# A change to a kernel

A Trainium2 kernel in raw Bass. Each change is traced through the code before it is run; then its result is given, and at the end why.

## The inputs

From the reference program:

~~~python
D_MODEL = 1024
BATCH = 1
SEQ = 256
DEPTH = 2
GRID_W = 64
CTX_LEN = 256
N_MIXERS = 2
POOL_WINDOWS = (2, 4, 8, 16)
POOL_GROUP = D_MODEL // len(POOL_WINDOWS)
DN_HEADS = 8
DN_DK = D_MODEL // DN_HEADS
DN_DV = D_MODEL // DN_HEADS
DN_CONV = 5
DN_CHUNK = 64
DN_HK = DN_HEADS * DN_DK
DN_HV = DN_HEADS * DN_DV
DN_PROJ = 2 * DN_HK + 2 * DN_HV + 4 * DN_HEADS
N_GROUPS = 4
EXPERTS_PER_GROUP = 4
N_EXPERTS = N_GROUPS * EXPERTS_PER_GROUP
TOP_K = 2
D_EXPERT = D_MODEL // 4
DEEPNORM_ALPHA = (2.0 * DEPTH) ** 0.25
DEEPNORM_BETA = (8.0 * DEPTH) ** -0.25
LN_EPS = 1e-5
N_POOL_LAYERS = (DEPTH + 1) // 2
N_DN_LAYERS = DEPTH // 2
kernel_name = "hybrid_pool_deltanet_moe_prefix_dit"
~~~

The reference program's inputs, by name, type and shape:

~~~text
x: float32 [1, 256, 1024]
c: float32 [1, 1024]
ctx: float32 [1, 256, 1024]
c_ctx: float32 [1024]
w_mod: float32 [2, 1024, 6144]
b_mod: float32 [2, 6144]
ln_g: float32 [2, 2, 1024]
ln_b: float32 [2, 2, 1024]
pool_w: float32 [1, 4, 256, 256]
pool_scale: float32 [1, 1024]
dn_w_in: float32 [1, 1024, 4128]
dn_conv: float32 [1, 5, 3072]
dn_a_log: float32 [1, 2, 8]
dn_dt_bias: float32 [1, 2, 8]
dn_norm: float32 [1, 128]
dn_w_out: float32 [1, 1024, 1024]
w_router: float32 [1024, 16]
b_router: float32 [16]
w_gate: float32 [2, 16, 1024, 256]
w_up: float32 [2, 16, 1024, 256]
w_down: float32 [2, 16, 256, 1024]
~~~

## The kernel

This version passes the check below. Parts that the changes do not touch are left out, as marked.

~~~python
import math
from contextlib import ExitStack
import concourse.bass as bass
from concourse import mybir
F32 = mybir.dt.float32
I32 = mybir.dt.int32
ALU = mybir.AluOpType
ACT = mybir.ActivationFunctionType
AXX = mybir.AxisListType.X
P = 128
D = 1024
KD = D // P
SEQ = 256
CTX = 256
GRID_W = 64
DEPTH = 2
HALF = P // 2
MT = SEQ // HALF
XT = SEQ // P
N_GROUPS = 4
PER_GROUP = 4
N_EXPERTS = N_GROUPS * PER_GROUP
FE = D // 4
FC = FE // P
WINDOWS = (2, 4, 8, 16)
NW = len(WINDOWS)
PG = D // NW
HEADS = 8
TAPS = 5
ALPHA = (2.0 * DEPTH) ** 0.25
LN_EPS = 1e-5
L2_EPS = 1e-6
BANK = 512
NCH = 6 * D // BANK
SHIFT1, SCALE1, GATE1, SHIFT2, SCALE2, GATE2 = range(6)
CONV_ROWS = TAPS * 3 * D // P
C_IDENT, C_ONES, C_UPPER, C_UPPER_IN, C_LOWER_IN, C_IOTA = 0, 1, 2, 3, 4, 5
C_NEG_F, C_NEG_B = 9, 10
C_LEVEL_F, C_LEVEL_B = 11, 18
N_CONST = 25
LEVELS = 7
def declare(nc, ctx):
# ... lines 43 to 45 left out
    def sb(name, shape, dt=F32):
        return ctx.enter_context(nc.sbuf_tensor(name, shape, dt))
# ... lines 48 to 52 left out
    m.bias = sb("mod_bias", [P, 3, BANK])
# ... lines 54 to 60 left out
    m.ps = ctx.enter_context(nc.psum_tensor("banks", [P, 8, BANK], F32))
# ... lines 62 to 68 left out
    v.ones = c[:, C_ONES * P:(C_ONES + 1) * P]
# ... lines 70 to 100 left out
    v.key = s[:, 576:592]
# ... lines 102 to 114 left out
    def __init__(self, n, tiles, x_tiles):
        self.n, self.tiles, self.x_tiles = n, tiles, x_tiles
        self.tag = f"moe{n}_"
        self.h_base = n * MT
def build(nc, in_x, in_c, in_ctx, in_c_ctx, in_w_mod, in_b_mod,
# ... lines 120 to 123 left out
    with ExitStack() as ctx:
# ... lines 125 to 127 left out
        def s(name):
            if name not in sems:
                sems[name] = ctx.enter_context(nc.semaphore(name))
            return sems[name]
        L0 = Layer(0, MT, tuple(range(MT)))
        L1 = Layer(1, XT, (0, 2))
        LN_BASE = {"ln0a_": 0, "ln0b_": MT, "ln1a_": 2 * MT, "ln1b_": 2 * MT + XT}
        H_BASE = {"ln0a_": 0, "ln1a_": MT}
        block = ctx.enter_context(nc.Block())
        def mod_vec(which):
            return m.mod[:, which * D:(which + 1) * D]
# ... lines 139 to 151 left out
        def pe_mod(pe, i, lhs, first):
            for j in range(3):
                pe.wait_ge(s(f"mod_w{j}"), 16 * i + 16)
                if not first:
                    pe.wait_ge(s("mod_copied"), 3 * i + j - 2)
                for k in range(KD):
                    mm = pe.matmul(m.ps[:, j, :], lhs(i, j)[:, k, :], v.mod_ring[j][:, k, :],
                                   start=(k == 0), stop=(k == KD - 1))
                mm.then_inc(s("mod_mm"), 1)
        def act_mod(act, i, layer):
            for j in range(3):
                n = 3 * (i - 4 * layer) + j
                act.wait_ge(s("mod_mm"), 3 * i + j + 1)
                act.copy(m.mod[:, bass.ds(n * BANK, BANK)], m.ps[:, j, :]).then_inc(s("mod_copied"), 1)
        def pool_mod(pool, i, layer):
            for j in range(3):
                n = 3 * (i - 4 * layer) + j
                pool.wait_ge(s("mod_copied"), 3 * i + j + 1)
                pool.wait_ge(s(f"mod_b{j}"), 16 * i + 16)
                dst = m.mod[:, bass.ds(n * BANK, BANK)]
                pool.tensor_tensor(dst, dst, m.bias[:, j, :], ALU.add).then_inc(s("mod_biased"), 1)
        def dve_norm(dve, tag, n, xt, y, y_wait, gate, mod_next, ln_wait):
            b = n % 2
# ... lines 175 to 202 left out
        def dve_modulate(dve, tag, n, xt, ht, which):
            c = LN_BASE[tag] + n
            dve.wait_ge(s("ln_x"), c + 1)
            h = m.h[:, ht, :]
            hc = H_BASE[tag] + n
            dve.scalar_tensor_tensor(out=h, in0=mod_vec(which[1]), scalar=1.0, in1=m.x[:, xt, :],
                                     op0=ALU.add, op1=ALU.mult).then_inc(s("ln_h_scaled"), 1)
            dve.wait_ge(s("ln_h_scaled"), hc + 1)
            dve.tensor_tensor(h, h, mod_vec(which[0]), ALU.add).then_inc(s("ln_h"), 1)
        def act_norm(act, tag, n, xt):
            b = n % 2
            c = LN_BASE[tag] + n
            act.wait_ge(s("ln_var"), c + 1)
            act.activation(v.std[:, b:b + 1], v.mean_var[:, b, 1:2], ACT.Sqrt, bias=v.eps).then_inc(s("ln_std"), 1)
            act.wait_ge(s("ln_centre"), c + 1)
            act.activation(v.tmp[:, b, :], m.x[:, xt, :], ACT.Identity, bias=v.shift_ln[:, b:b + 1],
                           scale=v.rstd[:, b:b + 1]).then_inc(s("ln_normed"), 1)
        v.eps = LN_EPS
        v.l2_eps = L2_EPS
# ... lines 222 to 225 left out
        def expert_dst(half):
            r = m.ring
            return (r[:, 3 * half, :].rearrange("p (k f) -> p k f", k=KD),
                    r[:, 3 * half + 1, :].rearrange("p (k f) -> p k f", k=KD),
                    r[:, 3 * half + 2, :].rearrange("p (k f) -> p k f", k=FC))
        def sp_expert(sp, L, e, half):
            srcs = (w_gate_flat, w_up_flat, w_down_flat)
            for w, dst in zip(srcs, expert_dst(half)):
                rows = D if w is not w_down_flat else FE
                base = (L.n * N_EXPERTS + e) * rows
                src = w[bass.ds(base, rows), :].rearrange("(k p) f -> p k f", p=P)
                sp.dma_start(dst, src).then_inc(s(L.tag + f"w{half}"), 16)
        def group_counts(eng, g):
            nt = eng.value_load(m.meta[0:1, bass.ds(g, 1)], min_val=1, max_val=MT)
            tb = eng.value_load(m.meta[0:1, bass.ds(g + N_GROUPS, 1)], min_val=0, max_val=MT * N_GROUPS)
            return nt, tb
        def sp_moe(sp, L):
            for e in range(2):
                sp_expert(sp, L, e, e)
            sp.wait_ge(s(L.tag + "meta"), 1)
            def group(g, more):
                nt, tb = group_counts(sp, g)
                for e in range(2 + 2 * more):
                    sp.wait_ge(s(L.tag + "down"), 4 * tb + (e + 1) * nt)
                    sp_expert(sp, L, 4 * g + e + 2, e % 2)
            with sp.Fori(0, N_GROUPS - 1) as g:
                group(g, True)
            group(N_GROUPS - 1, False)
        def sp_moe_drained(sp, L):
            nt, tb = group_counts(sp, N_GROUPS - 1)
            sp.wait_ge(s(L.tag + "down"), 4 * tb + 4 * nt)
# ... lines 257 to 284 left out
        def act_router(act, L):
            t_ = L.tag
            for n in range(2 * L.tiles):
                t, half = divmod(n, 2)
                act.wait_ge(s(t_ + "turned"), n + 1)
                act.copy(m.hT[:, 4 * half:4 * half + 4, t * P:(t + 1) * P],
                         m.ps[:, 6 + n % 2, :].rearrange("p (k n) -> p k n", k=4)).then_inc(s(t_ + "hT"), 1)
            act.wait_ge(s(t_ + "logits"), 1)
            act.copy(v.logits_T[:, 0:L.tiles * P], m.ps[0:N_EXPERTS, 4, 0:L.tiles * P]).then_inc(s(t_ + "logits_T"), 1)
            act.wait_ge(s(t_ + "logit_rows"), 1)
            act.activation(v.scores[:, 0:L.tiles * N_EXPERTS], m.ps[:, 5, 0:L.tiles * N_EXPERTS],
                           ACT.Sigmoid).then_inc(s(t_ + "scores"), 1)
        def dve_router(dve, L):
            t_ = L.tag
            T, E, G, Q = L.tiles, N_EXPERTS, N_GROUPS, PER_GROUP
            step = [0]
            def then(ins):
                step[0] += 1
                ins.then_inc(s(t_ + "route_step"), 1)
                dve.wait_ge(s(t_ + "route_step"), step[0])
# ... lines 305 to 369 left out
        def pe_moe(pe, L):
            t_ = L.tag
            T = L.tiles
# ... lines 373 to 431 left out
        def act_moe(act, L):
            t_ = L.tag
            T = L.tiles
# ... lines 435 to 456 left out
        def dve_moe(dve, L):
            t_ = L.tag
            T = L.tiles
# ... lines 460 to 463 left out
            def onehots(g, i, sem):
                for t in range(T):
                    ins = dve.tensor_scalar(v.onehot[:, t, :], v.const_iota[:, bass.ds(i * P, P)],
                                            v.key[:, bass.ds(g + t * N_GROUPS, 1)], None, ALU.is_equal)
                ins.then_inc(s(sem), 1)
# ... lines 469 to 524 left out
        def act_pool(act):
            act.wait_ge(s("pool_gate"), 1)
            for c in range(KD):
                act.wait_ge(s("pooled"), c + 1)
                act.copy(m.hT[:, c, :], m.ps[:, 3 + c % 2, :]).then_inc(s("pooled_T"), 1)
        def pool_y(t):
            return m.ps[:, 3 + 2 * (t % 2):5 + 2 * (t % 2), :].rearrange("p a n -> p (a n)")
        TT = (CTX + SEQ) // P
        CT = CTX // P
        ORDER = ((0, 1, 2, 3), (1, 0, 3, 2))
        a = m.arena
        at = [0]
        def take(n, shape=None, **kw):
            r = a[:, at[0]:at[0] + n]
            at[0] += n
            return r.rearrange(shape, **kw) if shape else r
        pad = [take(2 * 260, "p (s n) -> p s n", s=2), take(2 * 260, "p (s n) -> p s n", s=2),
               take(260, "p (s n) -> p s n", s=1)]
        kT = [take(512) for _ in range(2)]
        qT = [take(256) for _ in range(2)]
        vT = take(512)
        k_rows = take(512, "p (t n) -> p t n", t=TT)
        v_rows = take(512, "p (t n) -> p t n", t=TT)
        q_square = take(256)
        square = take(256, "p (t n) -> p t n", t=XT)
# ... lines 550 to 552 left out
        NBT = [take(512, "p (t n) -> p t n", t=TT) for _ in range(2)]
        QK = [take(256, "p (t n) -> p t n", t=XT) for _ in range(2)]
        X = [take(512, "p (t n) -> p t n", t=TT) for _ in range(2)]
# ... lines 556 to 567 left out
        NV = 2 * HEADS
# ... lines 569 to 571 left out
        assert at[0] <= 14336, at[0]
        conv_rows = k_rows.rearrange("p t n -> p (t n)")[0:CONV_ROWS, 0:P]
        abT = exp_q.rearrange("p d n -> p (d n)")[0:2 * NV, :]
        gcT = Pm[0][0:TT * NV, 0, :]
        along = m.x[:, 1, :].rearrange("p (d t n) -> p d t n", d=2, t=TT)
        k_square, norm = m.x[:, 3, 0:BANK], m.x[:, 3, BANK:2 * BANK]
        gc_dram = nc.dram_tensor("decay_rows", (TT * NV, P), F32).ap()
        oT = m.mod[:, 0:HEADS * SEQ].rearrange("p (h n) -> p h n", h=HEADS)
        head_w = [m.ring[:, 2 * b:2 * b + 2, :].rearrange("p a (c k n) -> p (a c) k n", c=2, k=KD) for b in range(2)]
        w_out = [m.h[:, :, :], m.ring[:, 4:6, :].rearrange("p a (c n) -> p (a c) n", c=2)]
        def vec(x, t, d, h):
            return x[:, bass.ds(t * NV + d * HEADS + h, 1)]
        def vecs(x, d, h):
            return x.rearrange("p (t c) -> p t c", t=TT)[:, :, bass.ds(d * HEADS + h, 1)].to_broadcast([P, TT, P])
        def marks(keys):
            return {k: n + 1 for n, k in enumerate(keys)}
        DIRS = (0, 1)
        LAST = LEVELS - 1
        RP = marks([(k, st, d) for st in range(TT) for k in ("kS", "v", "S") for d in DIRS
                    if not (k == "kS" and st == 0) and not (k == "S" and st == TT - 1)])
        RD = marks([(k, st, d) for st in range(TT) for ks in (("r",), ("vd", "vn"), ("S",)) for d in DIRS for k in ks
                    if not (k == "r" and st == 0) and not (k in ("vd", "S") and st == TT - 1)
                    and not (k == "vn" and st < CT)])
        def bank(n):
            return m.ps[:, n, :]
        def bank4(n):
            return m.ps[:, n, :].rearrange("p (t n) -> p t n", t=TT)
        def P_bank(d):
            return 3 * d
        def sp_heads_first(sp):
            sp.dma_start(conv_rows, in_dn_conv[0].rearrange("j (c n) -> (j c) n", n=P)).then_inc(s("dn_small"), 16)
            sp.dma_start(w_ab, in_dn_w_in[0].rearrange("(k p) n -> p k n", p=P)[:, :, 4 * D:4 * D + 2 * NV]
                         ).then_inc(s("dn_small"), 16)
            sp.dma_start(dt_b, in_dn_dt_bias[0].rearrange("d h -> (d h)").partition_broadcast(P)).then_inc(s("dn_small"), 16)
            sp.dma_start(a_neg, in_dn_a_log[0].rearrange("d h -> (d h)").partition_broadcast(P)).then_inc(s("dn_small"), 16)
            sp.dma_start(norm_g, in_dn_norm[0].partition_broadcast(P)).then_inc(s("dn_small"), 16)
        def sp_head(sp, h, b):
            w = in_dn_w_in[0].rearrange("(k p) n -> p k n", p=P)
            for j, c in enumerate((1, 2, 0, 3)):
                sp.dma_start(head_w[b][:, j, :, :], w[:, :, bass.ds(c * D + h * P, P)]).then_inc(s(f"head_w{b}"), 16)
        SIDE = {"k_rows": (6, 0), "k+": (6, 1), "out-": (6, 2), "q+": (6, 3), "k_norm+": (6, 4), "kk+": (6, 5),
                "v_rows": (7, 0), "v+": (7, 1), "z+": (7, 2), "q_norm+": (7, 3), "qk+": (7, 4)}
        AHEAD = {"k+": 0, "v+": 0, "q+": 1, "z+": 1, "k_norm+": 2, "q_norm+": 2, "kk+": 3, "qk+": 3}
        SETUP = -1
        def side(key, h, use=None):
            b, n = SIDE[key]
            if isinstance(h, int) and h == SETUP:
                return b, AHEAD[key]
            return b, (6 if b == 6 else 5) * h + 4 + (n if use is None else use)
        def side_free(pe, key, h, use=None):
            b, n = side(key, h, use)
            if not (isinstance(n, int) and n == 0):
                pe.wait_ge(s(f"side{b}_read"), n)
        def side_made(mm, key, h):
            mm.then_inc(s(f"side{side(key, h)[0]}_mm"), 1)
        def side_wait(eng, key, h, use=None):
            b, n = side(key, h, use)
            eng.wait_ge(s(f"side{b}_mm"), n + 1)
        def side_done(ins, key, h):
            ins.then_inc(s(f"side{side(key, h)[0]}_read"), 1)
        PROJ = ("k+", "v+", "q+", "z+")
        def pe_project(pe, h, b, j):
            nxt = h + 1
            if j == 0:
                pe.wait_ge(s(f"head_w{b}"), 64 * ((nxt - b) // 2) + 64 if isinstance(h, int) else 32 * (nxt - b) + 64)
            side_free(pe, PROJ[j], h)
            w = head_w[b][:, j, :, :]
            if j < 3:
                n0 = 0 if j < 2 else CTX
                for k in range(KD):
                    mm = pe.matmul(bank(6 + j % 2)[:, 0:CTX + SEQ - n0], w[:, k, :], m.hT[:, k, n0:CTX + SEQ],
                                   start=(k == 0), stop=(k == KD - 1))
            else:
                for t in range(XT):
                    for k in range(KD):
                        mm = pe.matmul(bank(7)[:, t * P:(t + 1) * P], m.hT[:, k, CTX + t * P:CTX + (t + 1) * P],
                                       w[:, k, :], start=(k == 0), stop=(k == KD - 1))
            side_made(mm, PROJ[j], h)
        def act_project(act, h, j):
            side_wait(act, PROJ[j], h)
            ahead = isinstance(h, int) and h == SETUP
            if j < 3:
                if not ahead:
                    act.wait_ge(s("conv_step"), 3 * TAPS * h + TAPS * (j + 1))
                n = 2 if j < 2 else 1
                side_done(act.copy(pad[j][:, :, 2:2 + SEQ], bank(6 + j % 2)[:, 0:n * SEQ].rearrange(
                    "p (s n) -> p s n", s=n)), PROJ[j], h)
            else:
                if not ahead:
                    act.wait_ge(s("z_gate"), h + 1)
                side_done(act.activation(z_silu, bank(7)[:, 0:SEQ].rearrange("p (t n) -> p t n", t=XT), ACT.Silu),
                          PROJ[j], h)
        def conv_out(j, b):
            return (kT[b], vT, qT[b])[j]
        def dve_conv(dve, h, b, j):
            bk, n_side = side(PROJ[j], h)
            dve.wait_ge(s(f"side{bk}_read"), n_side + 1)
            if j == 1 and not (isinstance(h, int) and h == SETUP):
                bk, n_side = side("v_rows", h)
                dve.wait_ge(s(f"side{bk}_read"), n_side + 1)
            n = 2 if j < 2 else 1
            out = conv_out(j, b).rearrange("p (s n) -> p s n", s=n)
            chunk = (HEADS, 2 * HEADS, 0)[j] + 1
            for c in range(TAPS):
                tap = taps[:, bass.ds(h + (c * 3 * HEADS + chunk), 1)]
                src = pad[j][:, :, c:c + SEQ]
                if c == 0:
                    ins = dve.tensor_scalar(out, src, tap, None, ALU.mult)
                else:
                    dve.wait_ge(s("conv_step"), 3 * TAPS * (h + 1) + TAPS * j + c)
                    ins = dve.scalar_tensor_tensor(out=out, in0=src, scalar=tap, in1=out, op0=ALU.mult, op1=ALU.add)
                ins.then_inc(s("conv_step"), 1)
        def act_conv(act, h, b, j):
            act.wait_ge(s("conv_step"), 3 * TAPS * (h + 1) + TAPS * (j + 1))
            act.activation(conv_out(j, b), conv_out(j, b), ACT.Silu).then_inc(s("conv_silu"), 1)
        def pool_square(pool, h, b, j, first=False):
            pool.wait_ge(s("conv_silu"), 3 * (h + 1) + (1, 0, 3)[j])
            if not (isinstance(h, int) and h == SETUP):
                side_wait(pool, ("k_norm+", None, "q_norm+")[j], SETUP if first else h - 1)
            src, dst = ((kT[b], k_square), None, (qT[b], q_square))[j]
            pool.tensor_tensor(dst, src, src, ALU.mult).then_inc(s("squares"), 1)
        def pe_norm(pe, h, j):
            key = ("k_norm+", None, "q_norm+")[j]
            side_free(pe, key, h)
            pe.wait_ge(s("squares"), 2 * (h + 1) + 1 + j // 2)
            src, n = ((k_square, 512), None, (q_square, 256))[j]
            side_made(pe.matmul(bank(6 + j // 2)[:, 0:n], v.ones, src, start=True, stop=True), key, h)
        def act_norm_root(act, h, j):
            key = ("k_norm+", None, "q_norm+")[j]
            side_wait(act, key, h)
            if j == 2:
                act.wait_ge(s("k_normed"), h + 2)
            elif not (isinstance(h, int) and h == SETUP):
                act.wait_ge(s("q_normed"), h + 1)
            n = 512 if j == 0 else 256
            side_done(act.activation(norm[:, 0:n], bank(6 + j // 2)[:, 0:n], ACT.Sqrt, bias=v.l2_eps), key, h)
        def dve_normed(dve, h, b, j):
            key = ("k_norm+", None, "q_norm+")[j]
            bk, n_side = side(key, h)
            dve.wait_ge(s(f"side{bk}_read"), n_side + 1)
            n = 512 if j == 0 else 256
            r = norm[:, 0:n]
            dve.reciprocal(r, r).then_inc(s("norm_step"), 1)
            dve.wait_ge(s("norm_step"), 2 * (h + 1) + 1 + j // 2)
            if j == 0:
                dve.tensor_tensor(kT[b], kT[b], r, ALU.mult).then_inc(s("k_normed"), 1)
            else:
                dve.scalar_tensor_tensor(out=qT[b], in0=r, scalar=float(P) ** -0.5, in1=qT[b], op0=ALU.mult,
                                         op1=ALU.mult).then_inc(s("q_normed"), 1)
        def sp_along(sp, h):
            if not (isinstance(h, int) and h == SETUP):
                sp.wait_ge(s("decay_exp"), 2 * (h + 1))
                sp.wait_ge(s("exp_q"), h + 1)
            rows = gc_dram.rearrange("(t d h) n -> h d t n", t=TT, d=2)[bass.ds(h + 1, 1)]
            for d in DIRS:
                sp.dma_start(along[:, d], rows[0, d].partition_broadcast(P)).then_inc(s("along"), 16)
        def dve_decay(dve, h):
            dve.wait_ge(s("along"), 32 * (h + 1) + 32)
            for d in DIRS:
                neg = m.const[:, (C_NEG_F + d) * P:(C_NEG_F + d + 1) * P].unsqueeze(1).to_broadcast([P, TT, P])
                dve.tensor_tensor(decay[d], along[:, d], neg, ALU.add).then_inc(s("decay_step"), 1)
            for d in DIRS:
                dve.wait_ge(s("decay_step"), 2 * (h + 1) + d + 1)
                dve.tensor_tensor(decay[d], decay[d], vecs(gc, d, h + 1), ALU.subtract).then_inc(s("decay_exp"), 1)
        def act_decay(act, h):
            act.wait_ge(s("along"), 32 * (h + 1) + 32)
            if not (isinstance(h, int) and h == SETUP):
                act.wait_ge(s("q_dec"), 2 * (h + 1))
            act.activation(exp_q.rearrange("p d (t n) -> p d t n", t=XT), along[:, :, CT:TT, :], ACT.Exp
                           ).then_inc(s("exp_q"), 1)
            for d in DIRS:
                act.wait_ge(s("decay_exp"), 2 * (h + 1) + d + 1)
                act.activation(decay[d], decay[d], ACT.Exp).then_inc(s("decay"), 1)
        def pe_products(pe, h, b, j):
            if j == 0:
                side_free(pe, "kk+", h)
                pe.wait_ge(s("k_normed"), h + 2)
                for t in range(TT):
                    mm = pe.matmul(bank(6)[:, t * P:(t + 1) * P], kT[b][:, t * P:(t + 1) * P],
                                   kT[b][:, t * P:(t + 1) * P], start=True, stop=True)
                side_made(mm, "kk+", h)
            else:
                side_free(pe, "qk+", h)
                pe.wait_ge(s("q_normed"), h + 2)
                for t in range(XT):
                    mm = pe.matmul(bank(7)[:, t * P:(t + 1) * P], kT[b][:, (CT + t) * P:(CT + t + 1) * P],
                                   qT[b][:, t * P:(t + 1) * P], start=True, stop=True)
                side_made(mm, "qk+", h)
        def dve_nbt(dve, h, d):
            side_wait(dve, "kk+", h)
            dve.wait_ge(s("decay"), 2 * (h + 1) + d + 1)
            ins = dve.tensor_tensor(NBT[d], decay[d], bank4(6), ALU.mult)
            if d == 0:
                ins.then_inc(s("nbt_step"), 1)
                dve.wait_ge(s("nbt_step"), h + 2)
            else:
                side_done(ins, "kk+", h)
                bk, n_side = side("kk+", h)
                dve.wait_ge(s(f"side{bk}_read"), n_side + 1)
            dve.tensor_tensor(NBT[d], NBT[d], vecs(beta, d, h + 1), ALU.mult).then_inc(s("nbt"), 1)
        def dve_queries(dve, h, b, first):
            side_wait(dve, "qk+", SETUP if first else h - 1)
            if not first:
                dve.wait_ge(s("o_done"), h)
            for d in DIRS:
                ins = dve.tensor_tensor(QK[d], decay[d][:, CT:TT, :],
                                        bank(7)[:, 0:SEQ].rearrange("p (t n) -> p t n", t=XT), ALU.mult)
            side_done(ins, "qk+", h)
            dve.wait_ge(s("exp_q"), h + 1)
            dve.wait_ge(s("q_normed"), h + 1)
            for d in DIRS:
                dve.tensor_tensor(qT_dec[d], qT[b], exp_q[:, d, :], ALU.mult).then_inc(s("q_dec"), 1)
        def pe_rows(pe, h, b, j):
            key = ("k_rows", "v_rows")[j]
            side_free(pe, key, h)
            if j == 1:
                pe.wait_ge(s("conv_silu"), 3 * h + 2)
            for t in range(TT):
                mm = pe.transpose(bank(6 + j)[:, t * P:(t + 1) * P], (kT[b], vT)[j][:, t * P:(t + 1) * P], v.ident)
            side_made(mm, key, h)
        def act_rows(act, h, j):
            key = ("k_rows", "v_rows")[j]
            side_wait(act, key, h)
            side_done(act.copy((k_rows, v_rows)[j], bank4(6 + j)), key, h)
        def pool_gate(pool, h, first):
            bk, n = side("z+", SETUP if first else h - 1)
            pool.wait_ge(s(f"side{bk}_read"), n + 1)
            if not first:
                pool.wait_ge(s("o_gated"), h)
            pool.tensor_tensor(z_gate, z_silu, norm_g.unsqueeze(1).to_broadcast([P, XT, P]), ALU.mult
                               ).then_inc(s("z_gate"), 1)
        def pe_inverse(pe, h, fill):
            def turn(n, d):
                pe.wait_ge(s("inv_x"), 2 * LEVELS * h + 2 * n + d + 1)
                for t in range(TT):
                    mm = pe.transpose(bank(P_bank(d) + 2)[:, t * P:(t + 1) * P], X[d][:, t, :], v.ident)
                mm.then_inc(s("inv_turned"), 1)
            for n in range(LEVELS):
                for d in DIRS:
                    if n == 0:
                        pe.wait_ge(s("nbt"), 2 * h + d + 1)
                    else:
                        pe.wait_ge(s("inv_x"), 2 * LEVELS * h + 2 * n + d - 1)
                    for t in range(TT):
                        out = bank(P_bank(d))[:, t * P:(t + 1) * P]
                        if n == 0:
                            mm = pe.transpose(out, NBT[d][:, t, :], v.ident)
                        else:
                            mm = pe.matmul(out, NBT[d][:, t, :], X[d][:, t, :], start=True, stop=True)
                    mm.then_inc(s("inv_p"), 1)
                    if n >= 1:
                        turn(n - 1, d)
                fill(n)
                if n == 0:
                    continue
                for d in DIRS:
                    pe.wait_ge(s("inv_pm"), 2 * LEVELS * h + 2 * n + d + 1)
                    pe.wait_ge(s("inv_xt"), 2 * LAST * h + 2 * n + d - 1)
                    l, r, out = (XTr[d], Pm[d], P_bank(d) + 1) if n < LAST else (Pm[d], XTr[d], P_bank(d) + 2)
                    for t in range(TT):
                        mm = pe.matmul(bank(out)[:, t * P:(t + 1) * P], l[:, t, :], r[:, t, :], start=True, stop=True)
                    mm.then_inc(s("inv_xp"), 1)
        def act_inverse(act, h, fill):
            for n in range(LAST):
                for d in DIRS:
                    act.wait_ge(s("inv_turned"), 2 * LAST * h + 2 * n + d + 1)
                    act.copy(XTr[d], bank4(P_bank(d) + 2)).then_inc(s("inv_xt"), 1)
                fill(n)
        def dve_inverse(dve, h, fill):
            for n in range(LEVELS):
                for d in DIRS:
                    level = m.const[:, ((C_LEVEL_F, C_LEVEL_B)[d] + n) * P:((C_LEVEL_F, C_LEVEL_B)[d] + n + 1) * P]
                    dve.wait_ge(s("inv_p"), 2 * LEVELS * h + 2 * n + d + 1)
                    dve.tensor_tensor(Pm[d], bank4(P_bank(d)), level.unsqueeze(1).to_broadcast([P, TT, P]), ALU.mult
                                      ).then_inc(s("inv_pm"), 1)
                for d in DIRS:
                    if n == 0:
                        dve.wait_ge(s("inv_pm"), 2 * LEVELS * h + d + 1)
                        ins = dve.tensor_tensor(X[d], v.ident.unsqueeze(1).to_broadcast([P, TT, P]), Pm[d], ALU.subtract)
                    else:
                        dve.wait_ge(s("inv_xp"), 2 * LAST * h + 2 * n + d - 1)
                        dst, b = (X[d], 1) if n < LAST else (XTr[d], 2)
                        ins = dve.tensor_tensor(dst, dst, bank4(P_bank(d) + b), ALU.subtract)
                    ins.then_inc(s("inv_x"), 1)
                fill(n)
        def pe_recur(pe, h, b, fill):
            rd = lambda key: pe.wait_ge(s("rec_done"), len(RD) * h + RD[key])
            pe.wait_ge(s("inv_x"), 2 * LEVELS * (h + 1))
            bk, n = side("v_rows", h)
            pe.wait_ge(s(f"side{bk}_read"), n + 1)
            for st in range(TT):
                for d in DIRS:
                    t = ORDER[d][st]
                    tile = slice(t * P, (t + 1) * P)
                    if st >= 1:
                        rd(("S", st - 1, d))
                        pe.matmul(bank(2 * d)[:, 0:P], kT[b][:, tile], state[d], start=True, stop=True
                                  ).then_inc(s("rec_mm"), 1)
                    if st >= CT:
                        q = slice((t - CT) * P, (t - CT + 1) * P)
                        pe.matmul(bank(4 + t - CT)[:, 0:P], qT_dec[d][:, q], state[d], start=(st == CT), stop=False)
                for d in DIRS:
                    t = ORDER[d][st]
                    if st >= 1:
                        rd(("r", st, d))
                    pe.matmul(bank(2 * d + 1)[:, 0:P], XTr[d][:, t, :], rest[d] if st else v_rows[:, t, :],
                              start=True, stop=True).then_inc(s("rec_mm"), 1)
                for d in DIRS:
                    t = ORDER[d][st]
                    if st < TT - 1:
                        rd(("vd", st, d))
                        pe.matmul(bank(2 * d)[:, 0:P], k_rows[:, t, :], v_dec[d], start=True, stop=True
                                  ).then_inc(s("rec_mm"), 1)
                    if st >= CT:
                        rd(("vn", st, d))
                        mm = pe.matmul(bank(4 + t - CT)[:, 0:P], QK[d][:, t - CT, :], v_new[d], start=False,
                                       stop=(st == TT - 1))
                if st < TT - 1:
                    fill(st)
            mm.then_inc(s("o_done"), 1)
        def dve_recur(dve, h, fill):
            rp = lambda key: dve.wait_ge(s("rec_mm"), len(RP) * h + RP[key])
            own = lambda key: dve.wait_ge(s("rec_done"), len(RD) * h + RD[key])
            done = lambda ins: ins.then_inc(s("rec_done"), 1)
            for st in range(TT):
                for d in DIRS:
                    t = ORDER[d][st]
                    if st >= 1:
                        rp(("kS", st, d))
                        done(dve.scalar_tensor_tensor(out=rest[d], in0=bank(2 * d)[:, 0:P], scalar=vec(neg_eg, t, d, h),
                                                      in1=v_rows[:, t, :], op0=ALU.mult, op1=ALU.add))
                for d in DIRS:
                    t = ORDER[d][st]
                    rp(("v", st, d))
                    if st < TT - 1:
                        done(dve.tensor_scalar(v_dec[d], bank(2 * d + 1)[:, 0:P], vec(bdec, t, d, h), None, ALU.mult))
                    if st >= CT:
                        done(dve.tensor_scalar(v_new[d], bank(2 * d + 1)[:, 0:P], vec(beta, t, d, h), None, ALU.mult))
                for d in DIRS:
                    t = ORDER[d][st]
                    if st < TT - 1:
                        rp(("S", st, d))
                        if st == 0:
                            done(dve.tensor_copy(state[d], bank(2 * d)[:, 0:P]))
                        else:
                            own(("S", st - 1, d))
                            done(dve.scalar_tensor_tensor(out=state[d], in0=state[d], scalar=vec(g_last, t, d, h),
                                                          in1=bank(2 * d)[:, 0:P], op0=ALU.mult, op1=ALU.add))
                fill(st)
        def act_output_rows(act, h):
            act.wait_ge(s("o_done"), h + 1)
            act.copy(o_rows, m.ps[:, 4:6, 0:P]).then_inc(s("o_rows"), 1)
        def act_output_std(act, h):
            act.wait_ge(s("o_squares"), h + 1)
            act.activation(o_ss, o_ss, ACT.Sqrt, bias=v.l2_eps, scale=1.0 / P).then_inc(s("o_std"), 1)
        def dve_output_squares(dve, h):
            dve.wait_ge(s("o_rows"), h + 1)
            dve.tensor_tensor(square, o_rows, o_rows, ALU.mult).then_inc(s("o_step"), 1)
            dve.wait_ge(s("o_step"), 3 * h + 1)
            dve.tensor_reduce(o_ss, square, AXX, ALU.add).then_inc(s("o_squares"), 1)
        def dve_output(dve, h):
            dve.wait_ge(s("o_std"), h + 1)
            dve.reciprocal(o_rs, o_ss).then_inc(s("o_step"), 1)
            dve.wait_ge(s("o_step"), 3 * h + 2)
            dve.tensor_tensor(o_rows, o_rows, o_rs.unsqueeze(2).to_broadcast([P, XT, P]), ALU.mult
                              ).then_inc(s("o_step"), 1)
            dve.wait_ge(s("o_step"), 3 * h + 3)
            dve.wait_ge(s("z_gate"), h + 1)
            dve.tensor_tensor(o_rows, o_rows, z_gate, ALU.mult).then_inc(s("o_gated"), 1)
        def pe_output(pe, h, use=None):
            side_free(pe, "out-", h, use)
            pe.wait_ge(s("o_gated"), h)
            for t in range(XT):
                mm = pe.transpose(bank(6)[:, t * P:(t + 1) * P], o_rows[:, t, :], v.ident)
            side_made(mm, "out-", h)
        def act_output(act, h, use=None):
            side_wait(act, "out-", h, use)
            side_done(act.copy(oT[:, bass.ds(h - 1, 1), :].rearrange("p a n -> p (a n)"), bank(6)[:, 0:SEQ]),
                      "out-", h)
        def pe_head(pe, h, b, first=False, last=False):
            def beside(n):
                if n == 0:
                    pe_rows(pe, h, b, 0)
                if n == 1:
                    pe_rows(pe, h, b, 1)
                if n == 2 and last:
                    pe_output(pe, h, 1)
                if last:
                    return
                if n in (1, 2, 3, 5):
                    pe_project(pe, h, 1 - b, (1, 2, 3, 5).index(n))
                if n == 2:
                    if first:
                        pe.sem_inc(s("side6_mm"), 1)
                    else:
                        pe_output(pe, h)
                if n == 4:
                    pe_norm(pe, h, 0)
                if n == 6:
                    pe_norm(pe, h, 2)
            if not first:
                pe.wait_ge(s("o_rows"), h)
            pe_inverse(pe, h, beside)
            pe_recur(pe, h, b, lambda st: pe_products(pe, h, 1 - b, st) if st < 2 and not last else None)
            if last:
                pe_output(pe, h + 1, 2 - 6)
        def act_head(act, h, b, first=False, last=False):
            act_rows(act, h, 0)
            def beside(n):
                if n == 0:
                    act_rows(act, h, 1)
                    if not first:
                        act_output_std(act, h - 1)
                if n == 1 and last:
                    act_output(act, h, 1)
                if last:
                    return
                if n < 2:
                    act_project(act, h, n)
                if n == 1:
                    if first:
                        act.wait_ge(s("side6_mm"), side("out-", h)[1] + 1)
                        act.sem_inc(s("side6_read"), 1)
                    else:
                        act_output(act, h)
                if n == 2:
                    act_conv(act, h, 1 - b, 0)
                    act_project(act, h, 2)
                if n == 3:
                    act_conv(act, h, 1 - b, 1)
                    act_decay(act, h)
                if n == 4:
                    act_conv(act, h, 1 - b, 2)
                    act_norm_root(act, h, 0)
                if n == 5:
                    act_project(act, h, 3)
                    act_norm_root(act, h, 2)
            act_inverse(act, h, beside)
            act_output_rows(act, h)
            if last:
                act_output_std(act, h)
                act_output(act, h + 1, 2 - 6)
        def dve_head(dve, h, b, first=False, last=False):
            def beside(n):
                if n == 0:
                    dve_queries(dve, h, b, first)
                    if not first:
                        dve_output_squares(dve, h - 1)
                if n == 1 and not first:
                    dve_output(dve, h - 1)
                if last:
                    return
                if n in (2, 3, 4):
                    dve_conv(dve, h, 1 - b, n - 2)
                if n == 2:
                    dve_decay(dve, h)
                if n in (5, 6):
                    dve_normed(dve, h, 1 - b, 2 * (n - 5))
            dve_inverse(dve, h, beside)
            dve_recur(dve, h, lambda st: dve_nbt(dve, h, st - 2) if st >= 2 and not last else None)
            if last:
                dve_output_squares(dve, h)
                dve_output(dve, h)
        def pool_head(pool, h, b, first=False, last=False):
            pool_gate(pool, h, first)
            if not last:
                pool_square(pool, h, 1 - b, 0, first)
                pool_square(pool, h, 1 - b, 2, first)
        def heads(eng, one):
            one(eng, 0, 0, first=True)
            with eng.Fori(0, (HEADS - 2) // 2) as i:
                one(eng, 2 * i + 1, 1)
                one(eng, 2 * i + 2, 0)
            one(eng, HEADS - 1, 1, last=True)
        def pe_dn_setup(pe):
            for n in range(2 * MT):
# ... lines 1048 to 1070 left out
            W = TT * NV
            pe.matmul(bank(3)[:, 0:W], v.upper_in, gate_a, start=True, stop=True)
            pe.matmul(bank(3)[:, W:2 * W], v.lower_in, gate_a, start=True, stop=True)
            pe.matmul(bank(3)[:, 2 * W:3 * W], v.ones, gate_a, start=True, stop=True).then_inc(s("cumulated"), 1)
            pe.wait_ge(s("cum_rows"), 1)
            pe.wait_ge(s("taps"), 1)
            pe.transpose(bank(5)[0:W, 0:P], gc, v.ident).then_inc(s("gc_turned"), 1)
            for j in (0, 2):
                pe_norm(pe, SETUP, j)
            for j in range(2):
                pe_products(pe, SETUP, 0, j)
        def act_dn_setup(act):
            for n in range(2 * MT):
                t, half = divmod(n, 2)
                act.wait_ge(s("dn_turned"), n + 1)
                src = m.ps[:, 6 + n % 2, :].rearrange("p (k n) -> p k n", k=4)
                for seg, c in ((CTX, 0), (0, HALF)):
                    act.copy(m.hT[:, 4 * half:4 * half + 4, seg + t * HALF:seg + (t + 1) * HALF], src[:, :, c:c + HALF]
                             ).then_inc(s("dn_hT"), 1)
            act.wait_ge(s("taps_turned"), 1)
# ... lines 1091 to 1102 left out
            act.wait_ge(s("soft_step"), 2)
            act.activation(soft, soft, ACT.Ln, bias=1.0).then_inc(s("soft_step"), 1)
            act.activation(a_neg, a_neg, ACT.Exp).then_inc(s("soft_step"), 1)
            act.wait_ge(s("gc_turned"), 1)
# ... lines 1107 to 1110 left out
            for j in range(3):
                act_conv(act, SETUP, 0, j)
            for j in (0, 2):
                act_norm_root(act, SETUP, j)
            act_decay(act, SETUP)
        def dve_dn_setup(dve):
# ... lines 1117 to 1119 left out
            def then(ins):
                n[0] += 1
                ins.then_inc(s("dn_step"), 1)
                dve.wait_ge(s("dn_step"), n[0])
# ... lines 1124 to 1134 left out
            W = TT * NV
            three = bank(3)[:, 0:3 * W].rearrange("p (a t c) -> p a t c", a=3, t=TT)
            gc3 = gc.rearrange("p (t c) -> p t c", t=TT)
            for d in DIRS:
                then(dve.tensor_copy(gc3[:, :, d * HEADS:(d + 1) * HEADS], three[:, d, :, d * HEADS:(d + 1) * HEADS]))
            then(dve.tensor_copy(total, bank(3)[:, 2 * W:3 * W]))
            dve.tensor_tensor(bdec, total, gc, ALU.subtract).then_inc(s("cum_rows"), 1)
            dve.wait_ge(s("exps"), 3)
            dve.wait_ge(s("beta"), 1)
            then(dve.tensor_scalar(neg_eg, neg_eg, -1.0, None, ALU.mult))
            then(dve.tensor_tensor(bdec, bdec, beta, ALU.mult))
            dve.wait_ge(s("taps"), 1)
            for j in range(3):
                dve_conv(dve, SETUP, 0, j)
            for j in (0, 2):
                dve_normed(dve, SETUP, 0, j)
            dve_decay(dve, SETUP)
            for d in DIRS:
                dve_nbt(dve, SETUP, d)
        def pe_dn_out(pe):
            pe.wait_ge(s("w_out"), 32)
            pe.wait_ge(s("side6_read"), 6 * (HEADS - 1) + 4 + 3)
            for t in range(XT):
                for half in range(2):
                    for h in range(HEADS):
                        mm = pe.matmul(bank(2 * t + half), oT[:, h, t * P:(t + 1) * P],
                                       w_out[h // 4][:, h % 4, half * BANK:(half + 1) * BANK],
                                       start=(h == 0), stop=(h == HEADS - 1))
                mm.then_inc(s("dn_y"), 1)
        def dn_y(t):
            return m.ps[:, 2 * t:2 * t + 2, :].rearrange("p a n -> p (a n)")
        def ln_loads(act, layer, sub):
            act.dma_start(m.ln[:, 0, :], in_ln_g[layer, sub].partition_broadcast(P)).then_inc(s("ln_vec"), 16)
            act.dma_start(m.ln[:, 1, :], in_ln_b[layer, sub].partition_broadcast(P)).then_inc(s("ln_vec"), 16)
        @block.sync
        def _(sp):
            sp_mod(sp, 0, 0, True)
            with sp.Fori(1, 4) as i:
                sp_mod(sp, i, 0, False)
# ... lines 1174 to 1182 left out
                sp_head(sp, b, b)
            sp.dma_start(w_out[1], in_dn_w_out[0][4 * P:8 * P, :].rearrange("(h p) n -> p h n", p=P)).then_inc(s("w_out"), 16)
            sp.wait_ge(s("in1_h"), MT)
            for t in range(XT):
                sp.dma_start(m.x[HALF:P, 2 * t, :], m.x[0:HALF, 2 * t + 1, :]).then_inc(s("x_moved"), 16)
            sp.wait_ge(s("dn_turned"), 2 * MT)
            sp.dma_start(w_out[0], in_dn_w_out[0][0:4 * P, :].rearrange("(h p) n -> p h n", p=P)).then_inc(s("w_out"), 16)
            sp.wait_ge(s("gcT"), 1)
            sp.dma_start(gc_dram, gcT).then_inc(s("gc_rows"), 16)
            sp.wait_ge(s("gc_rows"), 16)
            sp.wait_ge(s("x_moved"), 32)
            sp_along(sp, SETUP)
            sp_along(sp, 0)
            with sp.Fori(1, HEADS // 2) as i:
                for b in range(2):
                    sp.wait_ge(s("side7_mm"), 10 * i + 5 * b - 8)
                    sp_head(sp, 2 * i + b, b)
                    sp_along(sp, 2 * i + b - 1)
            sp.wait_ge(s("dn_y"), XT)
            sp_moe(sp, L1)
            for n, t in enumerate(L1.x_tiles):
                sp.wait_ge(s("ln_x"), 2 * MT + XT + n + 1)
                sp.dma_start(out_dram[0, n * P:(n + 1) * P, :], m.x[:, t, :]).then_inc(s("stored"), 16)
            sp.wait_ge(s("stored"), 16 * XT)
        @block.gpsimd
        def _(pool):
            pool_mod(pool, 0, 0)
            with pool.Fori(1, 4) as i:
                pool_mod(pool, i, 0)
            for i in range(4, 8):
                pool_mod(pool, i, 1)
            pool.wait_ge(s("cum_rows"), 1)
            pool.wait_ge(s("x_moved"), 32)
            pool_square(pool, SETUP, 0, 0)
            pool_square(pool, SETUP, 0, 2)
            heads(pool, pool_head)
# ... lines 1219 to 1296 left out
            def first_h(tag, biased):
                dve.wait_ge(s("mod_biased"), biased)
                for t in range(MT):
                    h = m.h[:, t, :]
                    dve.scalar_tensor_tensor(out=h, in0=mod_vec(SCALE1), scalar=1.0, in1=m.x[:, t, :],
                                             op0=ALU.add, op1=ALU.mult).then_inc(s(tag + "scaled"), 1)
                    dve.wait_ge(s(tag + "scaled"), t + 1)
                    dve.tensor_tensor(h, h, mod_vec(SHIFT1), ALU.add).then_inc(s(tag + "h"), 1)
# ... lines 1305 to 1342 left out
def constants():
# ... lines 1344 to 1346 left out
    def put(at, value):
        c[:, at * P:at * P + value.shape[1]] = value
# ... lines 1349 to 1353 left out
    put(C_IOTA, np.tile(np.arange(1, MT * P + 1), (P, 1)))
# ... lines 1355 to 1361 left out
    def box(n, k):
        b = np.zeros((n, n))
        for t in range(n):
            lo, hi = max(t - k // 2, 0), min(t + k - k // 2, n)
            b[t, lo:hi] = 1.0 / (hi - lo)
        return b
# ... lines 1368 to 1380 left out
_INS = ["x", "c", "ctx", "c_ctx", "w_mod", "b_mod", "ln_g", "ln_b", "pool_w", "pool_scale", "dn_w_in", "dn_conv",
        "dn_a_log", "dn_dt_bias", "dn_norm", "dn_w_out", "w_router", "b_router", "w_gate", "w_up", "w_down"]
def kernel(**inputs):
# ... lines 1384 to 1390 left out
    for name, a in given:
        a = _np.ascontiguousarray(a)
        arrays[f"in_{name}_dram"] = a
        args.append(nc.dram_tensor(f"in_{name}_dram", a.shape, F32, kind="ExternalInput").ap())
    args.append(nc.dram_tensor("out_dram", (1, SEQ, D), F32, kind="ExternalOutput").ap())
# ... lines 1396 to 1398 left out
~~~

## The check

Each version is built for the chip and then run in the instruction-level simulator with its race detector on. The run must end, and the outputs must be finite and agree with the reference within bounds. A version can fail by a data race, a semaphore race, a deadlock, NaN or inf, wrong values, a read of memory that it has not written, or a refusal by the build. The simulator fills memory that was never written with NaN and refuses most reads of bytes that still belong to an earlier tile.

## Change 1, to the kernel above

~~~diff
--- before.py
+++ after.py
@@ -609,15 +609,18 @@
             w = in_dn_w_in[0].rearrange("(k p) n -> p k n", p=P)
             for j, c in enumerate((1, 2, 0, 3)):
                 sp.dma_start(head_w[b][:, j, :, :], w[:, :, bass.ds(c * D + h * P, P)]).then_inc(s(f"head_w{b}"), 16)
-        SIDE = {"k_rows": (6, 0), "k+": (6, 1), "out-": (6, 2), "q+": (6, 3), "k_norm+": (6, 4), "kk+": (6, 5),
-                "v_rows": (7, 0), "v+": (7, 1), "z+": (7, 2), "q_norm+": (7, 3), "qk+": (7, 4)}
-        AHEAD = {"k+": 0, "v+": 0, "q+": 1, "z+": 1, "k_norm+": 2, "q_norm+": 2, "kk+": 3, "qk+": 3}
+        SIDE = {"k_rows": (6, 0), "k+": (6, 1), "out-": (6, 2), "q+": (6, 3), "k_norm+": (6, 4),
+                "q_norm+": (6, 5), "kk+": (6, 6), "v_rows": (7, 0), "v+": (7, 1), "z+": (7, 2), "qk+": (7, 3)}
+        SIDE6, SIDE7 = 7, 4
+        AHEAD6, AHEAD7 = 5, 3
+        AHEAD = {"k+": 0, "v+": 0, "q+": 1, "z+": 1, "k_norm+": 2, "q_norm+": 3, "kk+": 4, "qk+": 2}
         SETUP = -1
         def side(key, h, use=None):
             b, n = SIDE[key]
             if isinstance(h, int) and h == SETUP:
                 return b, AHEAD[key]
-            return b, (6 if b == 6 else 5) * h + 4 + (n if use is None else use)
+            per, ahead = (SIDE6, AHEAD6) if b == 6 else (SIDE7, AHEAD7)
+            return b, per * h + ahead + (n if use is None else use)
         def side_free(pe, key, h, use=None):
             b, n = side(key, h, use)
             if not (isinstance(n, int) and n == 0):
@@ -695,7 +698,7 @@
             side_free(pe, key, h)
             pe.wait_ge(s("squares"), 2 * (h + 1) + 1 + j // 2)
             src, n = ((k_square, 512), None, (q_square, 256))[j]
-            side_made(pe.matmul(bank(6 + j // 2)[:, 0:n], v.ones, src, start=True, stop=True), key, h)
+            side_made(pe.matmul(bank(6)[:, 0:n], v.ones, src, start=True, stop=True), key, h)
         def act_norm_root(act, h, j):
             key = ("k_norm+", None, "q_norm+")[j]
             side_wait(act, key, h)
@@ -704,7 +707,7 @@
             elif not (isinstance(h, int) and h == SETUP):
                 act.wait_ge(s("q_normed"), h + 1)
             n = 512 if j == 0 else 256
-            side_done(act.activation(norm[:, 0:n], bank(6 + j // 2)[:, 0:n], ACT.Sqrt, bias=v.l2_eps), key, h)
+            side_done(act.activation(norm[:, 0:n], bank(6)[:, 0:n], ACT.Sqrt, bias=v.l2_eps), key, h)
         def dve_normed(dve, h, b, j):
             key = ("k_norm+", None, "q_norm+")[j]
             bk, n_side = side(key, h)
@@ -960,6 +963,8 @@
                     return
                 if n in (1, 2, 3, 5):
                     pe_project(pe, h, 1 - b, (1, 2, 3, 5).index(n))
+                if n == 5:
+                    pe_norm(pe, h, 2)
                 if n == 2:
                     if first:
                         pe.sem_inc(s("side6_mm"), 1)
@@ -967,14 +972,12 @@
                         pe_output(pe, h)
                 if n == 4:
                     pe_norm(pe, h, 0)
-                if n == 6:
-                    pe_norm(pe, h, 2)
             if not first:
                 pe.wait_ge(s("o_rows"), h)
             pe_inverse(pe, h, beside)
             pe_recur(pe, h, b, lambda st: pe_products(pe, h, 1 - b, st) if st < 2 and not last else None)
             if last:
-                pe_output(pe, h + 1, 2 - 6)
+                pe_output(pe, h + 1, 2 - SIDE6)
         def act_head(act, h, b, first=False, last=False):
             act_rows(act, h, 0)
             def beside(n):
@@ -994,23 +997,23 @@
                         act.sem_inc(s("side6_read"), 1)
                     else:
                         act_output(act, h)
+                    act_conv(act, h, 1 - b, 0)
                 if n == 2:
-                    act_conv(act, h, 1 - b, 0)
                     act_project(act, h, 2)
-                if n == 3:
                     act_conv(act, h, 1 - b, 1)
                     act_decay(act, h)
-                if n == 4:
+                if n == 3:
                     act_conv(act, h, 1 - b, 2)
                     act_norm_root(act, h, 0)
+                if n == 4:
+                    act_norm_root(act, h, 2)
                 if n == 5:
                     act_project(act, h, 3)
-                    act_norm_root(act, h, 2)
             act_inverse(act, h, beside)
             act_output_rows(act, h)
             if last:
                 act_output_std(act, h)
-                act_output(act, h + 1, 2 - 6)
+                act_output(act, h + 1, 2 - SIDE6)
         def dve_head(dve, h, b, first=False, last=False):
             def beside(n):
                 if n == 0:
@@ -1021,12 +1024,12 @@
                     dve_output(dve, h - 1)
                 if last:
                     return
-                if n in (2, 3, 4):
-                    dve_conv(dve, h, 1 - b, n - 2)
-                if n == 2:
+                if n in (1, 2, 3):
+                    dve_conv(dve, h, 1 - b, n - 1)
+                if n == 1:
                     dve_decay(dve, h)
-                if n in (5, 6):
-                    dve_normed(dve, h, 1 - b, 2 * (n - 5))
+                if n in (4, 5):
+                    dve_normed(dve, h, 1 - b, 2 * (n - 4))
             dve_inverse(dve, h, beside)
             dve_recur(dve, h, lambda st: dve_nbt(dve, h, st - 2) if st >= 2 and not last else None)
             if last:
@@ -1153,7 +1156,7 @@
                 dve_nbt(dve, SETUP, d)
         def pe_dn_out(pe):
             pe.wait_ge(s("w_out"), 32)
-            pe.wait_ge(s("side6_read"), 6 * (HEADS - 1) + 4 + 3)
+            pe.wait_ge(s("side6_read"), SIDE6 * (HEADS - 1) + AHEAD6 + 3)
             for t in range(XT):
                 for half in range(2):
                     for h in range(HEADS):
@@ -1195,7 +1198,7 @@
             sp_along(sp, 0)
             with sp.Fori(1, HEADS // 2) as i:
                 for b in range(2):
-                    sp.wait_ge(s("side7_mm"), 10 * i + 5 * b - 8)
+                    sp.wait_ge(s("side7_mm"), SIDE7 * (2 * i + b - 3) + AHEAD7 + 3)
                     sp_head(sp, 2 * i + b, b)
                     sp_along(sp, 2 * i + b - 1)
             sp.wait_ge(s("dn_y"), XT)
~~~

### Trace

1. The diff, hunk by hunk.
   - `SIDE`, `AHEAD`, `side`: `q_norm+` moves from bank 7 to bank 6. Bank 6 takes 7 uses per head after 5 in setup; bank 7 takes 4 after 3. Affected semaphores: `side6_mm`, `side6_read`, `side7_mm`, `side7_read`.
   - `pe_norm`, `act_norm_root`: the operand is always `bank(6)`, 512 or 256 columns.
   - `pe_head`: `pe_norm(pe, h, 2)` moves from n=6 to n=5, after the z projection; the final `out-` use becomes `2 - SIDE6`.
   - `act_head`: conv 0 at n=1; conv 1 and decay at 2; conv 2 and k root at 3; q root at 4; z stays at 5.
   - `dve_head`: convs at 1, 2, 3; `dve_decay` at 1; `dve_normed` at 4 and 5.
   - `pe_dn_out`: new count on `side6_read`.
   - `sp`: new count on `side7_mm`.

2. Does PE's issue order match the new numbers? PE runs k_rows at n=0; v_rows and k+ at 1; v+ and out- at 2; q+ at 3; k_norm+ at 4; z+ and q_norm+ at 5; kk+ and qk+ during recurrence. Bank 6 therefore sees k_rows, k+, out-, q+, k_norm+, q_norm+, kk+, which are 0 to 6. Bank 7 sees v_rows, v+, z+, qk+, which are 0 to 3. Both match `SIDE`. At h=0 the head's first uses are 5 and 3. At h=1, k_rows is 12, straight after kk+ of head 0 at 5+6=11.

3. Setup. The printed tail runs `pe_norm` for j=0, 2 and then both products. Bank 6: k+ 0, q+ 1, k_norm+ 2, q_norm+ 3, kk+ 4. Bank 7: v+ 0, z+ 1, qk+ 2. The q norm waits for `side6_read` 3, which the k root's `side_done` provides; kk+ waits for 4, provided by the q root; the qk+ wait for 2 is met by the v and z reads. Head 0's k_rows waits for 5, reached by `dve_nbt` d=1. The projection lines of setup are left out in part; they go through helpers whose numbers agree.

4. Last head, h=7. k_rows is 49+5=54. `pe_output(pe, h, 1)` is 55. `pe_output(pe, h + 1, 2 - SIDE6)` is 56+5-5=56. `pe_dn_out` waits for 49+5+3=57 reads, exactly uses 0 to 56. The early `return` when `last` precedes the added `pe_norm`, so no extra use appears.

5. SP's weight reload. The wait is 4(2i+b-3)+6. For i=1, b=0 it is 2: setup's z+ (use 1) made. For i=1, b=1 it is 6: z+ of head 0 is use 3+2=5. For i=3, b=1 it is 22: z+ of head 4 is 16+3+2=21. Loading head H reuses the buffer last read in head H-3, whose last projection is z. The Trainium skill's TensorE page says matmuls complete in program order, so one increment on the last z matmul covers the earlier readers of `head_w`. The intermediate 2i-3 is -1 on the first trip, while the threshold itself is positive.

6. Can the earlier ACT work deadlock the inverse? PE's `inv_xp` at level n waits for ACT's copy n-1. ACT's fill(n-1) stands before copy n, which PE needs at level n+1 only after its fill(n+1). So ACT fill(k) may need PE fills up to k+2, and DVE fills up to k+1 that themselves need no later ACT fill.
   - ACT fill(1) needs PE fill(2) (v+, out-) and DVE fill(1) (conv 0). PE out- needs `o_gated`, from DVE fill(1). That fill needs `o_std` and the k+ read, both from ACT fill(0). It closes.
   - ACT fill(2) needs PE fill(3) (q+), DVE fill(2) (conv 1) and `decay_exp` from DVE fill(1). PE's q+ waits for the out- read, ACT fill(1). DVE conv 1 needs the v+ and v_rows reads, ACT fills 1 and 0.
   - ACT fill(3) needs DVE conv 2, which needs the q+ read of ACT fill(2), and PE fill(4) for k_norm. That needs Pool's k square, enabled by conv 0's Silu in ACT fill(1).

7. The tightest one is ACT fill(4), the q root. It needs `k_normed` h+2 from DVE fill(4) and `q_norm+` from PE fill(5). PE fill(5) waits for the k_norm read (ACT fill(3)), Pool's q square (conv 2's Silu, ACT fill(3)) and the v+ read. PE reaches it with `inv_x` of level 4, incremented before DVE fill(4). DVE fill(5) then waits for the q root, and its level 5 needs only copy 4, which precedes ACT fill(4). No cycle is formed.

8. Is `along` available for the earlier `dve_decay`? `sp_along(h)` waits for `decay_exp` 2(h+1) and `exp_q` h+1, made in head h-1 or setup. SP's wait before it for head H=h+1 is z+ of head h-2. Both precede head h; at h=1 these are 4, 2 and `side7_mm` 2.

9. Is `decay` overwritten too early? `dve_decay` now runs in DVE fill(1). Its readers are `dve_nbt`, earlier on DVE, and `dve_queries` in DVE fill(0). DVE's wait for `inv_xp` at level 1, whose matmuls waited for that level's `inv_pm`, covers those reads, and no other engine reads `decay` meanwhile. ACT's earlier Exp was awaited through `decay` in `dve_nbt`. `exp_q` is guarded by `q_dec` 2(h+1).

10. Conv targets one level earlier. `kT[1-b]` was last read by PE's kS matmuls of head h-1; `dve_recur` waited for their `rec_mm` counts before this head. `vT` is guarded by the `v_rows` read. `qT[1-b]` had its qk+ matmul awaited in `dve_queries(h-1)`, and its qT_dec reads on DVE are covered by the later `rec_mm` waits of `dve_recur(h-1)`, whose matmuls waited for `rec_done`.

11. `norm` and the squares. The k root waits for `q_normed` h+1 and the q root for `k_normed` h+2, so `norm` is never overwritten while in use. Pool's `q_square` waits for the previous q_norm matmul: at first, setup use 3, so `side6_mm` 4; at h=1, head 0's use 10, so 11.

12. Could mixed incrementers satisfy a wait wrongly? `side6_read` has ACT for uses other than kk+, and DVE for kk+. DVE's kk+ read follows a matmul that waited for the q root's read. `side7_read` has DVE only on qk+, after the z read, and v_rows waits for that. Each count has one meaning. The PSUM page's collision warning is met too: q_norm writes bank 6 only after the k root's read increments, and kk+ only after the q root's.

13. Forecast: the counts agree at setup, first, middle and last heads. The riskiest new access is q_norm's write of bank 6 right behind the k root, closed by `side_free(pe, key, h)` with `k_norm+` just below it. The schedule shift closes through `inv_xt` and `k_normed`. A pass is expected, with the left-out setup lines as the remaining doubt.

Verdict before the run: it passes the check (chance of passing: 91 in 100).

### Result

The version failed with a semaphore race.

~~~text
SemaphoreRace: Activation (I-1218) increments semaphore 174:side6_read from 7 to 8 and is not ordered after DVE (I-6016)'s wait for it >= 7, which can be met by Activation (I-1209) (incremented it to 7) and also by this update: on hardware the wait may pass after either.
~~~

## Trying a fix

At head 0 `k+` is use 6 and `out-` use 7 of bank 6. Activation's `k+` copy raises `side6_read` to 7; its bare `act.sem_inc` for the absent `out-` raises it to 8. The sequencer can run that increment while the copy is in flight, and `side6_mm` 8 depends only on PE work that never waited for the copy. The changed line `if n in (1, 2, 3):` puts conv 0, with its wait for 7, into DVE's fill(1). Formerly, at fill(2), `inv_xp` had required ACT's level-1 copies, queued behind the `k+` copy. Level 1 requires only level-0 copies. The repair must order the bare increment after read 7. A wait beside it does so and keeps the earlier convolution; later heads use a real, queue-ordered copy. PE's matching increment already follows `inv_x` 4.

~~~diff
--- before.py
+++ after.py
@@ -995,4 +995,5 @@
                     if first:
                         act.wait_ge(s("side6_mm"), side("out-", h)[1] + 1)
+                        act.wait_ge(s("side6_read"), side("out-", h)[1])
                         act.sem_inc(s("side6_read"), 1)
                     else:
~~~

The added threshold is 5 + 2 = 7, reached by the `k+` copy issued in ACT fill(0), so the new wait needs nothing later and cannot deadlock. The increment to 8 then follows all increments that DVE's wait counts. No count changes. PE's q projection still waits for 8. The remaining risk is a second ordering fault among the other moved convolutions and roots, or in left-out setup lines; the printed waits show none. Chance of passing: 88 in 100.

The patched version passed the check.

The run confirms that the added wait orders the placeholder increment after the `k+` read and that no other fault was found in this version; it was not run on a chip. The patch cures the fault and keeps every moved convolution. At head 0 ACT's sequencer now waits for the copy before the bare increment. The try said that the repair "must order the bare increment after read 7". That is one of two safe orders: placing it after DVE's wait for 7 would also be safe. `side_free(pe, "out-", h)` before PE's `sem_inc` would supply the same order.

## Why change 1 failed

For a wait for at least a count, a further increment is safe if it is ordered after the wait or after the increments that the wait counted. The lag of one inverse level had protected these lines. The Trainium skill's PSUM page says that a sequencer instruction waits only for earlier work to be dispatched, not completed, so on a chip the bare `sem_inc` could have stood in for the unfinished `k+` copy.

The trace in hindsight. Step 12 went wrong: "Each count has one meaning." It asked only whether ACT and DVE could swap increments, and took increments made by ACT to land in program order. That holds for its copies, not for a bare `sem_inc`. The test was to take each moved `side6_read` wait and ask what holds the next increment behind either that wait or the increments it counts.

Step 6 listed `out-` and conv 0 together as needs of ACT fill(1), but for deadlock only. It followed the middle heads, where `out-` is a real transpose and copy, and not the placeholder of the first head. Step 13 inherited the gap.

To carry over. When a schedule shift moves a wait on a shared counting semaphore, check that each further increment is ordered after the wait or after the increments it counts. A bare `sem_inc` placeholder does not follow the completion of earlier work on its own engine merely by standing behind it. Find the wait that orders it, as `inv_x` 4 does for PE's placeholder, and add one where there is none.
